# Reordering of the HGRN head tail and the opening projection, reduced-precision split of the bias-table product, and a different home for one attention output

A Trainium2 kernel in Tile, reviewed for correctness before it was run.

## The reference

~~~python
import math
import jax, jax.numpy as jnp
from jax import lax
import numpy as np
D_MODEL = 1024
BATCH = 1
SEQ = 256
DEPTH = 2
N_MIXERS = 2
N_A_LAYERS = (DEPTH + 1) // 2
N_B_LAYERS = DEPTH // 2
HGRN_EXPAND = 128
HGRN_HEADS = D_MODEL // HGRN_EXPAND
HGRN_FDIM = HGRN_HEADS * HGRN_EXPAND
HGRN_IDIM = D_MODEL // HGRN_HEADS
HGRN_CHUNK = 64
ATTN_HEADS = 8
ATTN_HEAD_DIM = D_MODEL // ATTN_HEADS
MOBA_BLOCK = 256
MOBA_TOPK = 3
MOBA_QCHUNK = 32
REL_BUCKETS = 32
REL_MAX_DISTANCE = 1024
D_FF = -(-(8 * D_MODEL) // (3 * 256)) * 256
RMS_EPS = 1e-6
kernel_name = "hgrn2_moba_interleaved_hybrid"
def rms_norm(x, g):
    xf = x.astype(jnp.float32)
    y = xf * lax.rsqrt(jnp.mean(xf * xf, axis=-1, keepdims=True) + RMS_EPS)
    return (y * g.astype(jnp.float32)).astype(x.dtype)
def t5_bucket(dist):
    n = jnp.maximum(dist, 0)
    max_exact = REL_BUCKETS // 2
    nf = jnp.maximum(n, max_exact).astype(jnp.float32)
    large = max_exact + (jnp.log(nf / max_exact) / math.log(REL_MAX_DISTANCE / max_exact)
                         * (REL_BUCKETS - max_exact)).astype(jnp.int32)
    large = jnp.minimum(large, REL_BUCKETS - 1)
    return jnp.where(n < max_exact, n, large)
def hgrn2_mixer(h, w_in, w_out, lb, out_norm):
    b_, s_, _ = h.shape
    f32 = jnp.float32
    proj = h @ w_in
    q, fz, inp, og = jnp.split(proj, [HGRN_FDIM, 2 * HGRN_FDIM, 2 * HGRN_FDIM + D_MODEL], axis=-1)
    q = jax.nn.silu(q.astype(f32))
    lbf = lb.astype(f32)
    f = lbf + (1.0 - lbf) * jax.nn.sigmoid(fz.astype(f32))
    k = 1.0 - f
    logf = jnp.log(f)
    nc = s_ // HGRN_CHUNK
    def to_chunks(t, d):
        return t.reshape(b_, nc, HGRN_CHUNK, HGRN_HEADS, d).transpose(1, 0, 3, 2, 4)
    qc = to_chunks(q, HGRN_EXPAND)
    kc = to_chunks(k, HGRN_EXPAND)
    gc = to_chunks(logf, HGRN_EXPAND)
    ic = to_chunks(inp.astype(f32), HGRN_IDIM)
    causal = jnp.tril(jnp.ones((HGRN_CHUNK, HGRN_CHUNK), dtype=bool))
    def step(state, xs):
        qb, kb, gb, ib = xs
        cum = jnp.cumsum(gb, axis=2)
        diff = cum[:, :, :, None, :] - cum[:, :, None, :, :]
        decay = jnp.exp(jnp.where(causal[:, :, None], diff, -jnp.inf))
        scores = jnp.einsum('bhtn,bhsn,bhtsn->bhts', qb, kb, decay)
        o = (jnp.einsum('bhts,bhsd->bhtd', scores, ib)
             + jnp.einsum('bhtn,bhnd->bhtd', qb * jnp.exp(cum), state))
        last = cum[:, :, -1:, :]
        state = (state * jnp.exp(last[:, :, 0, :, None])
                 + jnp.einsum('bhsn,bhsd->bhnd', kb * jnp.exp(last - cum), ib))
        return state, o
    s0 = jnp.zeros((b_, HGRN_HEADS, HGRN_EXPAND, HGRN_IDIM), f32)
    _, o = lax.scan(step, s0, (qc, kc, gc, ic))
    o = o.transpose(1, 0, 3, 2, 4).reshape(b_, s_, D_MODEL)
    o = rms_norm(o, out_norm) * jax.nn.sigmoid(og.astype(f32))
    return (o.astype(h.dtype) @ w_out).astype(h.dtype)
def moba_mixer(h, w_in, w_out, rel_table):
    b_, s_, _ = h.shape
    f32 = jnp.float32
    nh, dh = ATTN_HEADS, ATTN_HEAD_DIM
    q, k, v = jnp.split(h @ w_in, 3, axis=-1)
    heads = lambda t: t.reshape(b_, s_, nh, dh).transpose(0, 2, 1, 3)
    q, k, v = heads(q), heads(k), heads(v)
    nb = -(-s_ // MOBA_BLOCK)
    pad = nb * MOBA_BLOCK - s_
    kp = jnp.pad(k, ((0, 0), (0, 0), (0, pad), (0, 0)))
    vp = jnp.pad(v, ((0, 0), (0, 0), (0, pad), (0, 0)))
    kb = kp.reshape(b_, nh, nb, MOBA_BLOCK, dh)
    vb = vp.reshape(b_, nh, nb, MOBA_BLOCK, dh)
    kmean = jnp.mean(kb.astype(f32), axis=3)
    scale = dh ** -0.5
    nqc = s_ // MOBA_QCHUNK
    qch = q.reshape(b_, nh, nqc, MOBA_QCHUNK, dh).transpose(2, 0, 1, 3, 4)
    bi = jnp.arange(b_)[:, None, None, None]
    hi = jnp.arange(nh)[None, :, None, None]
    table_t = rel_table.T
    topk = min(MOBA_TOPK, nb)
    kk = topk * MOBA_BLOCK
    def chunk(args):
        c, qb = args
        q0 = c * MOBA_QCHUNK
        qpos = q0 + jnp.arange(MOBA_QCHUNK)
        j = q0 // MOBA_BLOCK
        gate = jnp.einsum('bhqd,bhnd->bhqn', qb.astype(f32), kmean)
        gate = jnp.where(jnp.arange(nb) < j, gate, -jnp.inf)
        _, sel = lax.top_k(gate, topk)
        sel_ok = jnp.arange(topk) < j
        ks = kb[bi, hi, sel]
        vs = vb[bi, hi, sel]
        s_sel = jnp.einsum('bhqd,bhqkpd->bhqkp', qb, ks).astype(f32) * scale
        kpos_sel = sel[..., None] * MOBA_BLOCK + jnp.arange(MOBA_BLOCK)
        bias_sel = table_t[hi[..., None], t5_bucket(qpos[:, None, None] - kpos_sel)]
        s_sel = jnp.where(sel_ok[:, None], s_sel + bias_sel.astype(f32), -jnp.inf)
        kown = lax.dynamic_slice_in_dim(kp, j * MOBA_BLOCK, MOBA_BLOCK, axis=2)
        vown = lax.dynamic_slice_in_dim(vp, j * MOBA_BLOCK, MOBA_BLOCK, axis=2)
        dist_own = qpos[:, None] - (j * MOBA_BLOCK + jnp.arange(MOBA_BLOCK))[None, :]
        bias_own = rel_table[t5_bucket(dist_own)].transpose(2, 0, 1).astype(f32)
        s_own = jnp.einsum('bhqd,bhpd->bhqp', qb, kown).astype(f32) * scale + bias_own
        s_own = jnp.where(dist_own >= 0, s_own, -jnp.inf)
        logits = jnp.concatenate([s_sel.reshape(b_, nh, MOBA_QCHUNK, kk), s_own], axis=-1)
        p = jax.nn.softmax(logits, axis=-1).astype(vb.dtype)
        p_sel = p[..., :kk].reshape(b_, nh, MOBA_QCHUNK, topk, MOBA_BLOCK)
        p_own = p[..., kk:]
        return (jnp.einsum('bhqkp,bhqkpd->bhqd', p_sel, vs)
                + jnp.einsum('bhqp,bhpd->bhqd', p_own, vown))
    o = lax.map(chunk, (jnp.arange(nqc), qch))
    o = o.transpose(1, 0, 3, 2, 4).reshape(b_, s_, D_MODEL)
    return (o @ w_out).astype(h.dtype)
def swiglu(h, w13, w2):
    g, u = jnp.split(h @ w13, 2, axis=-1)
    return ((jax.nn.silu(g) * u) @ w2).astype(h.dtype)
def setup_inputs(seed: int = 0) -> dict:
    key = jax.random.key(seed)
    ks = jax.random.split(key, 14)
    nrm = lambda k, shape, fan_in: jax.random.normal(k, shape, jnp.float32) * (fan_in ** -0.5)
    gain = lambda k, shape: 1.0 + 0.02 * jax.random.normal(k, shape, jnp.float32)
    return {
        "x": jax.random.normal(ks[0], (BATCH, SEQ, D_MODEL), jnp.float32),
        "norm_mix": gain(ks[1], (DEPTH, D_MODEL)),
        "norm_ffn": gain(ks[2], (DEPTH, D_MODEL)),
        "hgrn_w_in": nrm(ks[3], (N_A_LAYERS, D_MODEL, 2 * HGRN_FDIM + 2 * D_MODEL), D_MODEL),
        "hgrn_lb_logits": 1.0 + 0.1 * jax.random.normal(ks[4], (N_A_LAYERS + 1, HGRN_FDIM), jnp.float32),
        "hgrn_out_norm": gain(ks[5], (N_A_LAYERS, D_MODEL)),
        "hgrn_w_out": nrm(ks[6], (N_A_LAYERS, D_MODEL, D_MODEL), D_MODEL),
        "moba_w_in": nrm(ks[7], (N_B_LAYERS, D_MODEL, 3 * D_MODEL), D_MODEL),
        "moba_w_out": nrm(ks[8], (N_B_LAYERS, D_MODEL, D_MODEL), D_MODEL),
        "rel_bias_table": 0.5 * jax.random.normal(ks[9], (REL_BUCKETS, ATTN_HEADS), jnp.float32),
        "ffn_w13": nrm(ks[10], (DEPTH, D_MODEL, 2 * D_FF), D_MODEL),
        "ffn_w2": nrm(ks[11], (DEPTH, D_FF, D_MODEL), D_FF),
        "final_norm": gain(ks[12], (D_MODEL,)),
    }
def reference(x, norm_mix, norm_ffn, hgrn_w_in, hgrn_lb_logits, hgrn_out_norm, hgrn_w_out,
              moba_w_in, moba_w_out, rel_bias_table, ffn_w13, ffn_w2, final_norm):
    lb_all = jnp.cumsum(jax.nn.softmax(hgrn_lb_logits.astype(jnp.float32), axis=0), axis=0)[:N_A_LAYERS]
    h = x
    for layer in range(DEPTH):
        y = rms_norm(h, norm_mix[layer])
        idx = layer // N_MIXERS
        if layer % N_MIXERS == 0:
            y = hgrn2_mixer(y, hgrn_w_in[idx], hgrn_w_out[idx], lb_all[idx], hgrn_out_norm[idx])
        else:
            y = moba_mixer(y, moba_w_in[idx], moba_w_out[idx], rel_bias_table)
        h = h + y
        h = h + swiglu(rms_norm(h, norm_ffn[layer]), ffn_w13[layer], ffn_w2[layer])
    return rms_norm(h, final_norm)
_drawn_inputs = setup_inputs
def setup_inputs(seed=0):
    import zlib
    import numpy as np
    out = dict(_drawn_inputs(seed))
    spreads = {}
    factors = {'norm_mix': 3.82,
     'norm_ffn': 2.915,
     'hgrn_lb_logits': 6.041,
     'hgrn_out_norm': 4.554,
     'final_norm': 2.883}
    for name, (base, spread) in spreads.items():
        noise = np.random.default_rng([zlib.crc32(name.encode()), seed]).standard_normal(out[name].shape)
        drawn = base * np.exp(spread * noise) if base else spread * noise
        out[name] = __import__('jax').numpy.asarray(drawn.astype(out[name].dtype))
    for name, factor in factors.items():
        out[name] = (out[name] * factor).astype(out[name].dtype)
    return out
~~~

## The kernel before

This version passed the check below.

Parts that the change does not touch are left out, as marked.

~~~python
from contextlib import ExitStack
import concourse.bass as bass
import concourse.tile as tile
from concourse import mybir
from concourse._compat import with_exitstack
from concourse.masks import make_identity
FT = mybir.dt.float32
FR = mybir.dt.float32r
I32 = mybir.dt.int32
U8 = mybir.dt.uint8
AF = mybir.ActivationFunctionType
OP = mybir.AluOpType
P = 128
S = 256
D = 1024
DFF = 2816
NH = 8
KT = D // P
FTN = DFF // P
EPS = 1e-6
SCALE = float(P) ** -0.5
MASKED = -1.0e30
MAGIC = 0x5F3759DF
CHUNK = 1024
SUB = 1024
FIRST = (512, 512, 512, 512)
LEVELS = (1, 2, 4, 8, 16)
BUCKET_STARTS = tuple(range(17)) + (21, 27, 35, 46, 59, 77, 99, 128, 166, 216)
EARLY_HEADS = 2
HGRN_COLS = (D, 0, 3 * D)
def later_heads():
    for h in range(EARLY_HEADS, NH - 2):
        yield from ((h, what) for what in range(3))
    yield from ((h, what) for h in (NH - 2, NH - 1) for what in range(2))
    yield from ((h, 2) for h in (NH - 2, NH - 1))
def opening():
    wide = [(2 * D + 512 * n, 512) for n in range(2)]
    narrow = [(o + P * h, P) for h in range(EARLY_HEADS) for o in (D, 0, 3 * D)]
    plan, at = [], 0
    for k in range(KT - 2):
        todo = [list(wide), list(narrow)]
        while todo[0] or todo[1]:
            room = CHUNK - at
            some = todo[1] if todo[1] and (not todo[0] or room < 512 or (room < CHUNK and room % 512)) else todo[0]
            c, n = some.pop(0)
            plan.append(("hgrn_w_in", 0, k, c, n))
            at = (at + n) % CHUNK
    for c, n in narrow + wide:
        for k in (KT - 2, KT - 1):
            plan.append(("hgrn_w_in", 0, k, c, n))
    return plan
def weight_plan():
    plan = []
    def token_major(name, c0):
        for k in range(KT - 2):
            for nh in range(2):
                plan.append((name, 0, k, c0 + 512 * nh, 512))
        for nh in range(2):
            for k in (KT - 2, KT - 1):
                plan.append((name, 0, k, c0 + 512 * nh, 512))
    def column(name, layer, c0, ks=range(KT)):
        for k in ks:
            plan.append((name, layer, k, c0, P))
    def rows(name, layer, k):
        for j in range(KT):
            plan.append((name, layer, k, P * j, P))
    def last_rows(name, layer, nk):
        for j in range(KT):
# ... lines 69 to 110 left out
NCOLS = sum(p[4] for p in weight_plan())
NCHUNK = NCOLS // CHUNK
# ... lines 113 to 118 left out
class Ring:
    def __init__(self, make, bufs):
        self.make, self.bufs, self.past = make, bufs, []
    def new(self, held=False):
        b = Buf(self)
        b.held = held
# ... lines 125 to 127 left out
class Order:
    LAT = 130.0
    WINDOW = 450.0
    EARLY = 1500.0
# ... lines 132 to 138 left out
    def op(self, eng, cost, fn, reads=(), writes=(), alloc=(), due=0.0, nbytes=0, early=None):
# ... lines 140 to 152 left out
        for b in tuple(writes) + o.alloc:
            b.writers.append(o)
        self.wait[eng].append(o)
        return o
    def free_at(self, ring):
# ... lines 158 to 196 left out
    def pick(self, eng, limit):
# ... lines 198 to 204 left out
        return best
    def pump(self):
        moved = True
        while moved:
# ... lines 209 to 234 left out
    def written(self, *bufs):
# ... lines 236 to 245 left out
        self.need(cond)
    def main(self, cost, tiles=0.0):
        self.now += cost
        self.tile += tiles
    def flush(self):
        while any(self.wait.values()):
            self.pump()
            self.now += 25.0
def cv(n, fast=False):
    return ((n / 2 if fast else n) + 66) / 0.96
def ca(n, ptr=0):
    return n / 1.2 + 93 + 93 * ptr
def cg(n):
    return 150 + 2.1 * n
def ct(n):
    return 4 * max(n, P) / 2.4 + 3
MM = 109.2
@with_exitstack
def hybrid_trunk(ctx: ExitStack, tc: tile.TileContext, wts, xT, par, gfin, tab, onehot, masks, out):
    nc = tc.nc
    V, A, G, T = nc.vector, nc.scalar, nc.gpsimd, nc.tensor
    ctx.enter_context(tc.manual_schedule())
    sb = ctx.enter_context(tc.tile_pool(name="sb", bufs=1))
    ps = ctx.enter_context(tc.tile_pool(name="ps", bufs=4, space=bass.MemoryType.PSUM))
    dr = ctx.enter_context(tc.tile_pool(name="dr", bufs=1, space=bass.MemoryType.DRAM))
    od = Order()
    rings = {}
    def ring(tag, shape, bufs, dt=FT):
        if tag not in rings:
            rings[tag] = Ring(lambda: sb.tile(shape, dt, name=tag, tag=tag, bufs=bufs), bufs)
        return rings[tag]
    def walk(t, offset, *dims):
        a = t[:]
        return bass.AP(tensor=a.tensor, offset=a.offset + offset, ap=[a.ap[0], *[list(d) for d in dims]])
    def new(tag, shape, bufs=1, dt=FT, held=False):
        return ring(tag, shape, bufs, dt).new(held)
    def alias(tag, other, shape, dt=FT):
        o = rings[other]
        rings[tag] = Ring(lambda: sb.tile(shape, dt, name=tag, tag=other, bufs=o.bufs), o.bufs)
        rings[tag].past = o.past
    def lay_out():
        sb.tile([P, 96], FT, name="lead")
        for t in ("whi", "wlo"):
            ring(t, [P, SUB], NSUB, FR).make()
        sb.tile([P, 48], FT, name="gap")
# ... lines 291 to 296 left out
        sb.tile([P, 16], FT, name="gap2")
        for part in "hl":
            ring(f"z{part}", [P, S], 1, FR).make()
    def fixed(tag, shape, dt=FT):
        b = new(tag, shape, 1, dt)
        b.tile = b.ring.make()
        return b
    for g in "AB":
        rings["ps" + g] = Ring(lambda g=g: ps.tile([P, 512], FT, name="ps" + g, tag=g, bufs=4), 4)
    def bank(g, held=False):
        return rings["ps" + g].new(held)
    def main_bank(g):
# ... lines 309 to 320 left out
    RAW, NSUB = 6, 6
# ... lines 322 to 354 left out
    class Piece:
# ... lines 356 to 361 left out
        @property
        def lo(self):
            od.written(lo_b[self.i])
            return lo_b[self.i][:, self.c:self.c + self.n]
    keep = {"from": None}
    def piece(name, layer, k, c0, n):
# ... lines 368 to 377 left out
        return Piece(i, c, n)
    def free_subs(upto):
        for j in range(max(0, upto - 12), upto):
            if hi_b[j].held:
                hi_b[j].held = lo_b[j].held = False
                hi_b[j].readers.append(Mark(od.now))
                lo_b[j].readers.append(Mark(od.now))
    def mm(o, a, b, start=False, stop=False):
        T.matmul(o, a, b, start=start, stop=stop, skip_group_check=True)
    class X:
# ... lines 388 to 394 left out
        @property
        def lo(self):
            od.written(self.l)
            return self.l.tile
        def free(self):
            for b in (self.h, self.l):
                b.held = False
                b.readers.append(Mark(od.now))
    def across():
        return X("z", "", 1)
    def mm_w(o, w, x, start=False, stop=False):
        mm(o, w.hi, x.hi, start=start)
        od.main(MM)
# ... lines 408 to 411 left out
        od.pump()
    def mm_x(o, x, w, tt, start=False, stop=False, cost=2 * MM, tiles=2.0):
        c = slice(tt * P, tt * P + P)
        mm(o, x.hi[:, c], w.hi, start=start)
        od.main(cost, tiles / 3)
        mm(o, x.hi[:, c], w.lo)
        od.main(cost, tiles / 3)
        od.pump()
        mm(o, x.lo[:, c], w.hi, stop=stop)
        od.main(cost, tiles / 3)
        od.pump()
    warm = sb.tile([P, 1], FT, name="warm")
    V.memset(warm, 0.0)
    A.activation(warm, warm, AF.Copy)
    ones = sb.tile([P, 1], FT, name="ones")
    V.memset(ones, 1.0)
    mhalf = sb.tile([P, 2], FT, name="mhalf")
    V.memset(mhalf, -0.5)
    ident = sb.tile([P, P], FT, name="ident")
    make_identity(nc, ident)
    wb = main_bank("A")
    for _ in range(8):
        mm(wb[:, :P], ident, ident, start=True, stop=True)
    wb.held = False
    od.clock["A"] = 2900.0
    od.now = 1000.0
    pv = fixed("pv", [P, 8, KT])
    od.op("S", 60, lambda: A.dma_start(pv.tile, par), writes=[pv], nbytes=32768, due=-100)
    hT = sb.tile([P, KT, S], FT, name="hT")
    hb = [Buf(None) for _ in range(KT)]
    make_subs(4)
    for k0, k1 in ((0, 1), (1, 2), (2, 4), (4, 8)):
        od.op("S", 60, lambda k0=k0, k1=k1: nc.sync.dma_start(hT[:, k0:k1, :], xT[:, k0:k1, :]),
              writes=hb[k0:k1], nbytes=131072 * (k1 - k0), due=10 * k0 - 6)
    NMK = 2 * P + 64 * 2 * len(LEVELS)
    bt = new("bt", [P, NH * 3 * P])
    bt.tile = bt.ring.make()
    mk = fixed("mk", [P, NMK], U8)
    oh = fixed("oh", [33, 512])
    tb = fixed("tb", [33, NH])
    V.memset(tb[32:33, :], MASKED)
    def tables():
        od.op("S", 60, lambda: nc.sync.dma_start(mk.tile, masks), writes=[mk], nbytes=NMK * P, due=65)
        od.op("S", 60, lambda: nc.sync.dma_start(oh.tile, onehot), writes=[oh], nbytes=67584, due=100)
        od.op("S", 60, lambda: nc.sync.dma_start(tb[:32, :], tab), writes=[tb], nbytes=4000, due=100)
    gain = lambda i: pv[:, i, :]
    def split_x(x, k, g, due):
        hi, lo, h = x[k].h, x[k].l, hb[k]
        od.op("A", ca(S, 1), lambda: A.activation(hi.tile, hT[:, k, :], AF.Copy, scale=gain(g)[:, k:k + 1]),
              reads=[h, pv], alloc=[hi], due=due)
        od.op("V", 396, lambda: V.scalar_tensor_tensor(lo.tile, hT[:, k, :], gain(g)[:, k:k + 1], hi.tile.bitcast(FT),
                                                       op0=OP.mult, op1=OP.subtract),
              reads=[h, pv, hi], alloc=[lo], due=due + .1)
    class Stats:
        def __init__(self):
            self.acc = None
        def add(self, fn, n, bs, due):
            if self.acc is None:
                self.acc = a = new("sqacc", [P, 512], 2)
                od.op("A", ca(n), lambda: A.activation(a[:, :n], fn(), AF.Square), reads=bs, alloc=[a], due=due)
            else:
                a = self.acc
                s = new("sq", [P, 512], 2)
                od.op("A", ca(n), lambda: A.activation(s[:, :n], fn(), AF.Square), reads=bs, alloc=[s], due=due)
                od.op("V", cv(n), lambda: V.tensor_tensor(a[:, :n], a[:, :n], s[:, :n], op=OP.add),
                      reads=[s, a], writes=[a], due=due)
        def add_half(self, i, fn, bs, due):
            c = slice(i % 2 * S, i % 2 * S + S)
            if i % 2 == 0:
                self.part = new(*(("sqacc", [P, 512], 2) if self.acc is None else ("sq", [P, 512], 2)))
            s = self.part
            od.op("A", ca(S), lambda: A.activation(s[:, c], fn(), AF.Square), reads=bs if i % 2 == 0 else [*bs, s],
                  due=due, **(dict(alloc=[s]) if i % 2 == 0 else dict(writes=[s])))
            if i % 2 and self.acc is None:
                self.acc = s
            elif i % 2:
                a = self.acc
                od.op("V", cv(512), lambda: V.tensor_tensor(a.tile, a.tile, s.tile, op=OP.add), reads=[s, a], writes=[a],
                      due=due)
        def finish(self, g, due):
            a = self.acc
            b = bank(g)
            od.op("V", cv(S), lambda: V.tensor_tensor(a[:, :S], a[:, :S], a[:, S:], op=OP.add), reads=[a], writes=[a],
                  due=due)
            def sums():
                for tt in range(2):
                    mm(b[:, tt:tt + 1], a[:, tt * P:tt * P + P], ones, start=(tt == 0), stop=True)
            od.op("T", 430, sums, reads=[a], alloc=[b], due=due, early=700.0)
            v = new("nv", [P, 2], 2)
            od.op("V", 80, lambda: V.tensor_scalar(v.tile, b[:, :2], 1.0 / D, EPS, op0=OP.mult, op1=OP.add),
                  reads=[b], alloc=[v], due=due - 40)
            self.col = y = new("ny", [P, 2], 4)
# ... lines 504 to 570 left out
    for i in range(4):
        st0.add(lambda i=i: hT[:, 2 * i:2 * i + 2, :].rearrange("p j t -> p (j t)"), 512, hb[2 * i:2 * i + 2], 28 + 10 * i)
    st0.finish("A", 60)
    lbm, le, lb, oml = (fixed(n, [P, KT]) if n != "le" else fixed(n, [P, 2, KT]) for n in ("lbm", "le", "lb", "oml"))
    od.op("V", 80, lambda: V.tensor_tensor(lbm.tile, gain(5), gain(6), op=OP.max), reads=[pv], writes=[lbm], due=12)
    for i in range(2):
        od.op("V", 80, lambda i=i: V.tensor_tensor(le[:, i], gain(5 + i), lbm.tile, op=OP.subtract), reads=[lbm],
              writes=[le], due=12)
    od.op("A", 110, lambda: A.activation(le.tile, le.tile, AF.Exp), reads=[le], writes=[le], due=12)
    od.op("V", 80, lambda: V.tensor_tensor(lbm.tile, le[:, 0], le[:, 1], op=OP.add), reads=[le], writes=[lbm], due=30)
    od.op("V", 120, lambda: V.reciprocal(lbm.tile, lbm.tile), reads=[lbm], writes=[lbm], due=30)
    od.op("V", 80, lambda: V.tensor_tensor(lb.tile, le[:, 0], lbm.tile, op=OP.mult), reads=[le, lbm], writes=[lb], due=30)
    od.op("V", 80, lambda: V.tensor_scalar(oml.tile, lb.tile, -1.0, 1.0, op0=OP.mult, op1=OP.add), reads=[lb],
          writes=[oml], due=30)
    xs = {k: X("x", k) for k in range(KT)}
    def scaled_x(k):
        f = new("xsf", [P, S], 3)
        hi, lo = xs[k].h, xs[k].l
        due = 84 + 1.5 * k - od.tile
        od.op("V", 396, lambda: V.scalar_tensor_tensor(f.tile, hT[:, k, :], gain(0)[:, k:k + 1], st0.row.tile,
                                                       op0=OP.mult, op1=OP.mult), reads=[st0.row, hb[k]],
              alloc=[f], due=due)
        od.op("A", ca(S), lambda: A.activation(hi.tile, f.tile, AF.Copy), reads=[f], alloc=[hi], due=due)
        od.op("V", cv(S), lambda: V.tensor_tensor(lo.tile, f.tile, hi.tile.bitcast(FT), op=OP.subtract),
              reads=[f, hi], alloc=[lo], due=due)
    for k in range(KT):
        scaled_x(k)
    ii = new("ii", [P, 2, D])
    ii.tile = ii.ring.make()
    ii.ring.past.append(ii)
    def evac_i(nh, tt, b):
        od.op("A", ca(512, 1), lambda: A.activation(ii[:, tt, 512 * nh:512 * nh + 512], b[:, :], AF.Copy,
                                                    scale=st0.col[:, tt:tt + 1]),
              reads=[b, st0.col], writes=[ii], due=4)
    wides = {2 * D + 512 * n: [main_bank("B") for _ in range(2)] for n in range(2)}
    cols = [o + P * h for h in range(EARLY_HEADS) for o in (D, 0, 3 * D)]
    halves = [main_bank("A") for _ in range(len(cols) // 2)]
    spots = {c: (halves[i // 2], i % 2 * S) for i, c in enumerate(cols)}
    for i, (_, _, k, c, n) in enumerate(opening()[:-2 * (len(cols) + 2)]):
        if i == 32:
            tables()
        w = piece("hgrn_w_in", 0, k, c, n)
        if n == 512:
            for tt in range(2):
                mm_x(wides[c][tt][:, :], x0[k], w, tt, start=(k == 0))
        else:
            b, o = spots[c]
            mm_w(b[:, o:o + S], w, x0[k], start=(k == 0 and o == 0))
    cores = {}
    def finished(i):
        h, what = i // 3, i % 3
        b, o = spots[cols[i]]
        if what == 0:
            cores[h] = Core(h)
        v = View(b, o)
        (cores[h].forget, cores[h].query, cores[h].gate)[what](v)
    def close():
        for i, c in enumerate(cols):
            b, o = spots[c]
            for k in (KT - 2, KT - 1):
                mm_w(b[:, o:o + S], piece("hgrn_w_in", 0, k, c, P), x0[k], stop=(k == KT - 1))
            if o:
                wrote(b)
                finished(i - 1)
                finished(i)
                b.held = False
        for nh in range(2):
            c = 2 * D + 512 * nh
            keep["from"] = ws["sub"]
            w = [piece("hgrn_w_in", 0, k, c, 512) for k in (KT - 2, KT - 1)]
            for tt in range(2):
                b = wides[c][tt]
                for n, k in enumerate((KT - 2, KT - 1)):
                    mm_x(b[:, :], x0[k], w[n], tt, stop=(n == 1))
                wrote(b)
                evac_i(nh, tt, b)
                b.held = False
            keep["from"] = None
            free_subs(ws["sub"])
    pms = [fixed(f"pm{i}", [P, 3, P]) for i in range(2)]
    for t in pms:
        od.op("G", 300, lambda t=t: G.memset(t.tile, 0.0), writes=[t], due=0)
    us = {}
    sto = Stats()
    class View:
        def __init__(self, b, o):
            self.b, self.o = b, o
    def normed(h, b, due):
        if h >= EARLY_HEADS:
            return b, lambda: b[:, :S]
# ... lines 661 to 665 left out
    class Core:
# ... lines 667 to 674 left out
        def forget(self, b):
            h, f = self.h, self.f
            b, src = normed(h, b, 6)
            sg = new("sgf", [P, S], 2)
            od.op("A", ca(S), lambda: A.activation(sg.tile, src(), AF.Sigmoid), reads=[b], alloc=[sg], due=6)
            od.op("A", ca(S, 2), lambda: A.activation(f.tile, sg.tile, AF.Identity, scale=oml[:, h:h + 1],
                                                      bias=lb[:, h:h + 1]), reads=[sg, oml, lb], alloc=[f], due=6)
# ... lines 682 to 687 left out
            for m in (1, 2, 4, 8, 16, 32):
                a, t = self.tot[m], new(f"tot{2 * m}", [P, S // (2 * m)], 2)
                self.tot[2 * m] = t
                def prod(e, a=a, t=t):
                    v = a.tile.rearrange("p (b z) -> p b z", z=2)
                    e.tensor_tensor(t.tile, v[:, :, 0], v[:, :, 1], op=OP.mult)
                if m < 4:
                    od.op("V", cv(P // m), lambda prod=prod: prod(V), reads=[a], alloc=[t], due=7)
                else:
                    od.op("G", 120 + 6.6 * (P // m), lambda prod=prod: prod(G), reads=[a], alloc=[t], due=8)
        def query(self, b):
            f, t = self.f, self.t
            b, src = normed(self.h, b, 6)
            sg = new("sgq", [P, S], 3)
            self.plain = sg
            halves = lambda v: v.rearrange("p (a x) -> p a x", a=2)
            od.op("A", ca(S), lambda: A.activation(sg.tile, src(), AF.Sigmoid), reads=[b], alloc=[sg], due=6)
            od.op("V", cv(S), lambda: V.tensor_tensor(sg.tile, src(), sg.tile, op=OP.mult), reads=[b, sg], writes=[sg],
                  due=6)
            o = od.op("V", cv(S), lambda: V.tensor_tensor(walk(t.tile, 0, [384, 2], [1, P]), halves(sg.tile), halves(f.tile),
                                                          op=OP.mult), reads=[sg, f], writes=[t], due=7)
            o.deps.append(t.writers[0])
            for n, m in enumerate((1, 2, 4, 8, 16, 32, 64)):
                self.step(m, 9 + 3 * n)
            if self.h >= EARLY_HEADS:
                self.scores(30)
        def gate(self, b):
            so = self.so
            b, src = normed(self.h, b, 12)
            od.op("A", ca(S), lambda: A.activation(so.tile, src(), AF.Sigmoid), reads=[b], alloc=[so], due=12)
        def step(self, m, due):
            t, tot = self.t, self.tot[m]
            e = self.E[m]
            nb = 64 // m
            od.op("A", ca(P), lambda: A.activation(walk(e.tile, m, [-m, 2], [2 * m, nb], [1, m]),
                                                   walk(t.tile, P + m, [P - m, 2], [2 * m, nb], [1, m]), AF.Copy),
                  reads=[t], alloc=[e], due=due)
            o = od.op("A", ca(P), lambda: A.activation(e[:, P:].rearrange("p (a b x) -> p a b x", a=2, x=m),
                                                       walk(t.tile, m, [384 - m, 2], [2 * m, nb], [1, m]), AF.Copy),
                      reads=[t], writes=[e], due=due)
            o.deps.append(e.writers[0])
            if m < 64:
                v = lambda: walk(t.tile, m, [S - m, 2], [2 * m, 2 * nb], [1, m])
                od.op("V", 365, lambda: V.tensor_tensor(v(), v(), walk(tot.tile, 0, [1, 2], [2, 2 * nb], [0, m]),
                                                          op=OP.mult), reads=[t, tot], writes=[t], due=due)
            else:
                v = lambda: walk(t.tile, S, [P, 2], [1, 64])
                od.op("V", cv(P), lambda: V.tensor_tensor(v(), v(), walk(tot.tile, 1, [2, 2], [0, 64]), op=OP.mult),
                      reads=[t, tot], writes=[t], due=due)
        def scores(self, due):
            h, E, own, q, w = self.h, self.E, self.own, self.plain, self.t
            pm = pms[h % 2]
            moff = {m: 2 * P + P * i for i, m in enumerate(LEVELS)}
            def take(b, c, m):
                dst = walk(pm.tile.rearrange("p a t -> p (a t)"), m, [2 * P - m, 2], [2 * m, 64 // m], [1, m])
                shape = lambda t: t.rearrange("p (a b x) -> p a b x", a=2, x=m)
                V.copy_predicated(dst, shape(mk[:, moff[m]:moff[m] + P]), shape(b[:, c:c + P]))
            def level(b, c, m):
                mm(b[:, c:c + P], E[m][:, :P], E[m][:, P:], start=True, stop=True)
            late = 400.0 if h == NH - 1 else 3000.0
            b0, b1, b3 = bank("A"), bank("A"), bank("A")
            def small():
                for i in range(4):
                    level(b0, P * i, 1 << i)
            def middle():
                level(b1, 0, 16)
                level(b1, P, 32)
                for a in (0, P):
                    mm(b1[:, S + a:S + a + P], own[:, a:a + P], q[:, a:a + P], start=True, stop=True)
            def large():
                level(b3, 0, 64)
                mm(b3[:, P:2 * P], walk(w.tile, S, [1, P]), walk(w.tile, 384, [1, P]), start=True, stop=True)
            od.op("T", 890, small, reads=[E[1], E[2], E[4], E[8]], alloc=[b0], due=due, early=late)
            for i in range(4):
                od.op("V", 330, lambda i=i: take(b0, P * i, 1 << i), reads=[b0, mk], writes=[pm], due=due)
            od.op("T", 890, middle, reads=[E[16], E[32], own, q], alloc=[b1], due=due, early=late)
            od.op("V", 300, lambda: take(b1, 0, 16), reads=[b1, mk], writes=[pm], due=due)
            def blocks():
                for i, (r, a, c) in enumerate(((0, 0, 32), (64, 0, 96), (32, 2, 0), (96, 2, 64))):
                    A.activation(pm[r:r + 32, a, c:c + 32], b1[r:r + 32, P + 32 * i:P + 32 * i + 32], AF.Copy)
            od.op("A", 700, blocks, reads=[b1], writes=[pm], due=due)
            def diagonal():
                V.copy_predicated(pm[:, 0:3:2, :], mk[:, :2 * P].rearrange("p (a x) -> p a x", a=2),
                                  b1[:, S:].rearrange("p (a x) -> p a x", a=2))
            od.op("V", cv(S), diagonal, reads=[b1, mk], writes=[pm], due=due)
            od.op("T", 450, large, reads=[E[64], w], alloc=[b3], due=due, early=late)
            def far():
                A.activation(pm[0:64, 0, 64:], b3[0:64, :64], AF.Copy)
                A.activation(pm[64:, 2, :64], b3[64:, 64:P], AF.Copy)
                A.activation(pm[:, 1, :], b3[:, P:2 * P], AF.Copy)
            od.op("A", 600, far, reads=[b3], writes=[pm], due=due)
            b4 = bank("A")
            hs = slice(h * P, h * P + P)
            def values():
                mm(b4[:, :S], ii[:, 0, hs], pm[:, 0:2, :].rearrange("p a t -> p (a t)"), start=True)
                mm(b4[:, P:S], ii[:, 1, hs], pm[:, 2, :], stop=True)
            od.op("T", ct(S) + ct(P), values, reads=[ii, pm], alloc=[b4], due=due, early=late)
            self.b4 = b4
        def result(self):
# ... lines 787 to 793 left out
            sto.add_half(h, lambda: b4[:, :S], [b4], due)
            od.op("A", ca(S), lambda: A.activation(hi.tile, u.tile, AF.Copy), reads=[u], alloc=[hi], due=due)
            od.op("V", cv(S), lambda: V.tensor_tensor(lo.tile, u.tile, hi.tile.bitcast(FT), op=OP.subtract),
                  reads=[u, hi], alloc=[lo], due=due)
    close()
    for k in range(KT):
        x0[k].free()
    for h in range(EARLY_HEADS):
        cores[h].scores(12 + 4 * h)
        cores[h].result()
    for h, what in later_heads():
        b = feature_major("hgrn_w_in", 0, HGRN_COLS[what] + P * h, xs, "B")
        if what == 0:
            cores[h] = Core(h)
        (cores[h].forget, cores[h].query, cores[h].gate)[what](b)
        if what == 2:
            cores[h].result()
    for k in range(KT):
        xs[k].free()
    sto.finish("A", 40)
    ring("yt", [P, 2, S], 3)
    for n, m in enumerate((1, 2, 4, 8, 16, 32, 64)):
        alias(f"hh{n}", f"q{m}", [P, S], FR)
        alias(f"hl{n}", f"k{m}", [P, S], FR)
    alias("lg", "yt", [P, 512])
    alias("pt", "sq", [P, 512])
    x1 = {k: X("x", k) for k in range(KT)}
    st1 = Stats()
    banks = []
    for k in range(KT):
        out_rows("hgrn_w_out", 0, k, us, banks, KT, lambda i: residual(i, banks[i], x1, 2, st1, sto.row, 4 * i), "B")
    st1.finish("B", 30)
    REP = 16
    scr = dr.tile([P, 512], FT, name="scr")
    scr_b = Buf(None)
    e = rings["lg"].new()
    eb = bank("B")
    tbr = new("tbr", [33, P])
    od.op("A", ca(P), lambda: A.activation(tbr.tile.rearrange("b (h r) -> b h r", r=REP),
                                           tb.tile.unsqueeze(2).to_broadcast([33, NH, REP]), AF.Copy),
          reads=[tb], alloc=[tbr], due=80)
    od.op("T", ct(512), lambda: mm(eb[:, :], tbr.tile, oh.tile, start=True, stop=True), reads=[tbr, oh], alloc=[eb], due=80)
    od.op("A", ca(512), lambda: A.activation(e.tile, eb[:, :], AF.Copy), reads=[eb], alloc=[e], due=80)
    od.op("G", 1000, lambda: G.dma_start(scr, e.tile), reads=[e], writes=[scr_b], nbytes=262144, due=80)
    for a in range(P // REP):
        for c0, n, at, step in ((0, P, REP * a, 1), (P, S, S - 1 - REP * a, -1)):
            od.op("G", 1000, lambda a=a, c0=c0, n=n, at=at, step=step: G.dma_start(
                bt[REP * a:REP * a + REP, :].rearrange("p (h s) -> p h s", h=NH)[:, :, c0:c0 + n],
                bass.AP(tensor=scr.tensor, offset=scr.offset + at, ap=[[512 + step, REP], [REP * 512, NH], [1, n]])),
                reads=[scr_b], writes=[bt], nbytes=512 * n, due=90)
    def swiglu(layer, x, stats, gu, down):
        hs = {}
        def hidden(j, b):
            gs = new("sgq", [P, S], 3)
            sg = new("u", [P, S], 3)
            due = 6
            od.op("V", cv(S), lambda: V.tensor_tensor(gs.tile, b[:, :S], stats.row.tile, op=OP.mult),
                  reads=[b, stats.row], alloc=[gs], due=due)
            od.op("A", ca(S), lambda: A.activation(sg.tile, gs.tile, AF.Sigmoid), reads=[gs], alloc=[sg], due=due)
            od.op("V", cv(S), lambda: V.tensor_tensor(gs.tile, gs.tile, sg.tile, op=OP.mult), reads=[sg], writes=[gs], due=due)
            od.op("V", cv(S), lambda: V.tensor_tensor(sg.tile, b[:, S:], gs.tile, op=OP.mult), reads=[b, gs], writes=[sg],
                  due=due)
            x = across() if (layer, j) == (0, 0) else X("h", j % 7)
            hi, lo = x.h, x.l
            od.op("A", ca(S), lambda: A.activation(hi.tile, sg.tile, AF.Copy), reads=[sg], alloc=[hi], due=due + 6)
            od.op("V", cv(S), lambda: V.tensor_tensor(lo.tile, sg.tile, hi.tile.bitcast(FT), op=OP.subtract),
                  reads=[sg, hi], alloc=[lo], due=due + 6)
            hs[j] = x
        bk = [main_bank(gu) for _ in range(4)]
        for k in range(KT - 2):
            w = {}
            keep["from"] = ws["sub"]
            for j in range(4):
                for half in range(2):
                    w[j, half] = piece("ffn_w13", layer, k, half * DFF + P * j, P)
                    o = bk[j][:, half * S:half * S + S]
                    mm(o, w[j, half].hi, x[k].hi, start=(k == 0 and half == 0))
                    od.main(MM)
                    mm(o, w[j, half].lo, x[k].hi)
                    od.main(MM, .67)
# ... lines 874 to 905 left out
    acc = {}
    def down0(k, hs, last=False):
        if not acc:
            acc[0] = [main_bank("B") for _ in range(4)]
# ... lines 910 to 934 left out
    def attend(h, qb, kb):
# ... lines 936 to 955 left out
        def scores():
            mm(b[:, :P], q[:, :P], k[:, :P], start=True, stop=True)
            mm(b[:, P:384], qs[:, :P], kh.tile)
            mm(b[:, P:384], qs[:, P:], kh.tile)
            mm(b[:, P:384], qs[:, :P], kl.tile, stop=True)
        od.op("T", ct(P) + 3 * MM, scores, reads=[q, k, qs, kh, kl], alloc=[b], due=8)
        def logits():
            for tt, c, hc in parts:
                cut = lambda t: t.rearrange("p (c x) -> p c x", x=P)
                V.tensor_tensor_reduce(cut(lg(c)), cut(b[:, c]), bias[:, hc], 1.0, -3.0e38, OP.add, OP.max,
                                       mx[:, tt:tt + 1])
            V.tensor_scalar(mx.tile, mx.tile, -1.0, None, op0=OP.mult)
        od.op("V", cv(P) + cv(S) + 200, logits, reads=[b, bt], alloc=[lgb, mx], due=10)
        def exps():
            for tt, c, _ in parts:
                A.activation(lg(c), lg(c), AF.Exp, bias=mx[:, tt:tt + 1], accum_out=sm[:, tt:tt + 1])
        od.op("A", 1000, exps, reads=[lgb, mx], writes=[lgb], alloc=[sm], due=12)
        def norm():
            V.reciprocal(sm.tile, sm.tile)
            for tt, c, _ in parts:
                V.tensor_scalar(lg(c), lg(c), sm[:, tt:tt + 1], None, op0=OP.mult)
        od.op("V", 500, norm, reads=[lgb, sm], writes=[lgb], due=14)
        b2 = bank("B")
        def flip():
            for i in range(3):
                T.transpose(b2[:, i * P:i * P + P], lg(slice(i * P, i * P + P)), ident)
        od.op("T", 330, flip, reads=[lgb], alloc=[b2], due=16)
        od.op("A", ca(S), lambda: A.activation(ph.tile, b2[:, :S], AF.Copy), reads=[b2], alloc=[ph], due=18)
        od.op("A", ca(P), lambda: A.activation(pt(slice(0, P)), b2[:, S:384], AF.Copy), reads=[b2], alloc=[ptb], due=18)
        od.op("V", cv(S), lambda: V.tensor_tensor(pl.tile, b2[:, :S], ph.tile.bitcast(FT), op=OP.subtract),
              reads=[b2, ph], alloc=[pl], due=18)
        b3 = bank("B")
        def values():
            w = vsplit[h]
            mm(b3[:, :S], w[:, :P], ph.tile, start=True)
            mm(b3[:, :S], w[:, P:], ph.tile)
            mm(b3[:, :S], w[:, :P], pl.tile)
            mm(b3[:, P:S], vv[:, 1, hs], pt(slice(0, P)), stop=True)
        od.op("T", ct(P) + 3 * MM, values, reads=[vv, vsplit[h], ptb, ph, pl], alloc=[b3], due=20)
        ao[h] = X("x", h) if h else across()
        hi, lo = ao[h].h, ao[h].l
        od.op("A", ca(S), lambda: A.activation(hi.tile, b3[:, :S], AF.Copy), reads=[b3], alloc=[hi], due=22)
        od.op("V", cv(S), lambda: V.tensor_tensor(lo.tile, b3[:, :S], hi.tile.bitcast(FT), op=OP.subtract),
              reads=[b3, hi], alloc=[lo], due=22)
    for h in range(NH):
        qb = feature_major("moba_w_in", 0, P * h, x2, "A")
        kb = feature_major("moba_w_in", 0, D + P * h, x2, "A")
        attend(h, qb, kb)
    for k in range(KT):
        x2[k].free()
    x3 = {k: X("x", k) for k in range(KT)}
    st3 = Stats()
    banks3 = []
    for k in range(KT):
        out_rows("moba_w_out", 0, k, ao, banks3, KT, lambda i: residual(i, banks3[i], x3, 3, st3, None, 4 * i), "A")
    st3.finish("A", 40)
    gf = new("bt", None)
    gf.tile = bt.tile[:, :D]
    od.op("S", 60, lambda: A.dma_start(gf.tile, gfin.to_broadcast([P, D])), writes=[bt], nbytes=524288, due=60)
    ht = new("ii", [P, 2, D])
    def flip_h(tt, half):
        b = bank("A")
        def turn():
            for i in range(4):
                T.transpose(b[:, i * P:i * P + P], hT[:, 4 * half + i, tt * P:tt * P + P], ident)
        od.op("T", 450, turn, reads=hb, alloc=[b], due=24, early=7000.0 + 1500.0 * (2 * tt + half))
        al = dict(alloc=[ht]) if (tt, half) == (0, 0) else dict(writes=[ht])
        o = od.op("A", ca(512), lambda: A.activation(ht[:, tt, 512 * half:512 * half + 512], b[:, :], AF.Copy),
                  reads=[b], due=24 + tt + half, **al)
        if o.alloc == ():
            o.deps.append(ht.writers[0])
    for i in range(4):
        flip_h(i // 2, i % 2)
    acc1 = {}
    FIN = ((0, 0, 512), (1, 0, 512))
    class Final:
        def __init__(self, tt):
# ... lines 1033 to 1035 left out
            self.s = new("fs", [P, 3], 2)
        def part(self, i):
            nh, o, n = FIN[i]
            y, s, tt, b = self.y, self.s, self.tt, acc1[0][nh][self.tt]
# ... lines 1040 to 1052 left out
        def end(self):
# ... lines 1054 to 1066 left out
            for i, (nh, o, n) in enumerate(FIN):
# ... lines 1068 to 1075 left out
                od.op("S", 60, lambda c2=c2, e=(A, nc.sync)[i]: e.dma_start(out[tt * P:tt * P + P, c2], y[:, c2]),
                      reads=[y], nbytes=262144, due=due)
    def down1(k, hs, last=False):
        if k == 2:
            od.op("A", ca(D), lambda: A.activation(gf.tile, gf.tile, AF.Copy, scale=-(float(D) ** 0.5) / 2), reads=[bt],
# ... lines 1081 to 1108 left out
def _constants():
# ... lines 1110 to 1118 left out
    m = [np.tile(np.eye(P, dtype=np.float32), (1, 2))]
# ... lines 1120 to 1124 left out
def kernel(**inputs):
# ... lines 1126 to 1142 left out
    aps = [nc.dram_tensor(n, v.shape, mybir.dt.from_np(v.dtype), kind="ExternalInput").ap() for n, v in arrays.items()]
    aps.append(nc.dram_tensor("out_0_dram", (S, D), FT, kind="ExternalOutput").ap())
# ... lines 1145 to 1149 left out
~~~

## The change

The edit removes tensor-engine stalls at several points of the two-layer trunk. The last four HGRN heads now run all their forget and query projections before their gate projections, so gate matmuls fill the time while scores finish. The opening wide products issue the high-by-high terms first and the terms with low parts later, because the low parts arrive last. The relative-bias table is expanded by two float32r matmuls of a high/low split instead of one float32 matmul, and the spare buffer pair moves from attention head 0 to head 5.

~~~diff
--- before.py
+++ after.py
@@ -28,12 +28,12 @@
 BUCKET_STARTS = tuple(range(17)) + (21, 27, 35, 46, 59, 77, 99, 128, 166, 216)
 EARLY_HEADS = 2
 HGRN_COLS = (D, 0, 3 * D)
 def later_heads():
-    for h in range(EARLY_HEADS, NH - 2):
+    for h in range(EARLY_HEADS, NH - 4):
         yield from ((h, what) for what in range(3))
-    yield from ((h, what) for h in (NH - 2, NH - 1) for what in range(2))
-    yield from ((h, 2) for h in (NH - 2, NH - 1))
+    yield from ((h, what) for h in range(NH - 4, NH) for what in range(2))
+    yield from ((h, 2) for h in range(NH - 4, NH))
 def opening():
     wide = [(2 * D + 512 * n, 512) for n in range(2)]
     narrow = [(o + P * h, P) for h in range(EARLY_HEADS) for o in (D, 0, 3 * D)]
     plan, at = [], 0
@@ -447,8 +447,9 @@
     bt = new("bt", [P, NH * 3 * P])
     bt.tile = bt.ring.make()
     mk = fixed("mk", [P, NMK], U8)
     oh = fixed("oh", [33, 512])
+    ohr = fixed("ohr", [33, 512], FR)
     tb = fixed("tb", [33, NH])
     V.memset(tb[32:33, :], MASKED)
     def tables():
         od.op("S", 60, lambda: nc.sync.dma_start(mk.tile, masks), writes=[mk], nbytes=NMK * P, due=65)
@@ -458,11 +459,13 @@
     def split_x(x, k, g, due):
         hi, lo, h = x[k].h, x[k].l, hb[k]
         od.op("A", ca(S, 1), lambda: A.activation(hi.tile, hT[:, k, :], AF.Copy, scale=gain(g)[:, k:k + 1]),
               reads=[h, pv], alloc=[hi], due=due)
-        od.op("V", 396, lambda: V.scalar_tensor_tensor(lo.tile, hT[:, k, :], gain(g)[:, k:k + 1], hi.tile.bitcast(FT),
-                                                       op0=OP.mult, op1=OP.subtract),
-              reads=[h, pv, hi], alloc=[lo], due=due + .1)
+        o = od.op("V", 396, lambda: V.scalar_tensor_tensor(lo.tile, hT[:, k, :], gain(g)[:, k:k + 1], hi.tile.bitcast(FT),
+                                                           op0=OP.mult, op1=OP.subtract),
+                  reads=[h, pv, hi], alloc=[lo], due=due + .1)
+        if k == 0:
+            o.deps += hi_b[0].writers
     class Stats:
         def __init__(self):
             self.acc = None
         def add(self, fn, n, bs, due):
@@ -605,15 +608,34 @@
     wides = {2 * D + 512 * n: [main_bank("B") for _ in range(2)] for n in range(2)}
     cols = [o + P * h for h in range(EARLY_HEADS) for o in (D, 0, 3 * D)]
     halves = [main_bank("A") for _ in range(len(cols) // 2)]
     spots = {c: (halves[i // 2], i % 2 * S) for i, c in enumerate(cols)}
+    part = []
+    keep["from"] = 0
+    def mm_p(o, x, w, tt, start=False):
+        mm(o, x[:, tt * P:tt * P + P], w, start=start)
+        od.main(2 * MM, 2 / 3)
+        od.pump()
     for i, (_, _, k, c, n) in enumerate(opening()[:-2 * (len(cols) + 2)]):
         if i == 32:
             tables()
         w = piece("hgrn_w_in", 0, k, c, n)
         if n == 512:
-            for tt in range(2):
-                mm_x(wides[c][tt][:, :], x0[k], w, tt, start=(k == 0))
+            part.append((c, w))
+            if len(part) < (2 if k == 0 else 1):
+                continue
+            for c, w in part:
+                for tt in range(2):
+                    mm_p(wides[c][tt][:, :], x0[k].hi, w.hi, tt, start=(k == 0))
+                for tt in range(2):
+                    mm_p(wides[c][tt][:, :], x0[k].lo, w.hi, tt)
+            for c, w in part:
+                for tt in range(2):
+                    mm_p(wides[c][tt][:, :], x0[k].hi, w.lo, tt)
+            part.clear()
+            if k == 0:
+                keep["from"] = None
+                free_subs(ws["sub"])
         else:
             b, o = spots[c]
             mm_w(b[:, o:o + S], w, x0[k], start=(k == 0 and o == 0))
     cores = {}
@@ -712,10 +734,11 @@
             if self.h >= EARLY_HEADS:
                 self.scores(30)
         def gate(self, b):
             so = self.so
-            b, src = normed(self.h, b, 12)
-            od.op("A", ca(S), lambda: A.activation(so.tile, src(), AF.Sigmoid), reads=[b], alloc=[so], due=12)
+            due = 12 if self.h < NH - 4 else -40
+            b, src = normed(self.h, b, due)
+            od.op("A", ca(S), lambda: A.activation(so.tile, src(), AF.Sigmoid), reads=[b], alloc=[so], due=due)
         def step(self, m, due):
             t, tot = self.t, self.tot[m]
             e = self.E[m]
             nb = 64 // m
@@ -743,9 +766,9 @@
                 shape = lambda t: t.rearrange("p (a b x) -> p a b x", a=2, x=m)
                 V.copy_predicated(dst, shape(mk[:, moff[m]:moff[m] + P]), shape(b[:, c:c + P]))
             def level(b, c, m):
                 mm(b[:, c:c + P], E[m][:, :P], E[m][:, P:], start=True, stop=True)
-            late = 400.0 if h == NH - 1 else 3000.0
+            late = 1000.0 if h == NH - 1 else 3000.0
             b0, b1, b3 = bank("A"), bank("A"), bank("A")
             def small():
                 for i in range(4):
                     level(b0, P * i, 1 << i)
@@ -827,13 +850,20 @@
     scr = dr.tile([P, 512], FT, name="scr")
     scr_b = Buf(None)
     e = rings["lg"].new()
     eb = bank("B")
-    tbr = new("tbr", [33, P])
+    tbr, tbh, tbl = new("tbr", [33, P]), new("tbh", [33, P], 1, FR), new("tbl", [33, P], 1, FR)
     od.op("A", ca(P), lambda: A.activation(tbr.tile.rearrange("b (h r) -> b h r", r=REP),
                                            tb.tile.unsqueeze(2).to_broadcast([33, NH, REP]), AF.Copy),
           reads=[tb], alloc=[tbr], due=80)
-    od.op("T", ct(512), lambda: mm(eb[:, :], tbr.tile, oh.tile, start=True, stop=True), reads=[tbr, oh], alloc=[eb], due=80)
+    od.op("A", ca(512), lambda: A.activation(ohr.tile, oh.tile, AF.Copy), reads=[oh], writes=[ohr], due=80)
+    od.op("A", ca(P), lambda: A.activation(tbh.tile, tbr.tile, AF.Copy), reads=[tbr], alloc=[tbh], due=80)
+    od.op("V", cv(P), lambda: V.tensor_tensor(tbl.tile, tbr.tile, tbh.tile.bitcast(FT), op=OP.subtract), reads=[tbr, tbh],
+          alloc=[tbl], due=80)
+    def rows_of_table():
+        mm(eb[:, :], tbh.tile, ohr.tile, start=True)
+        mm(eb[:, :], tbl.tile, ohr.tile, stop=True)
+    od.op("T", 4 * MM, rows_of_table, reads=[tbh, tbl, ohr], alloc=[eb], due=80)
     od.op("A", ca(512), lambda: A.activation(e.tile, eb[:, :], AF.Copy), reads=[eb], alloc=[e], due=80)
     od.op("G", 1000, lambda: G.dma_start(scr, e.tile), reads=[e], writes=[scr_b], nbytes=262144, due=80)
     for a in range(P // REP):
         for c0, n, at, step in ((0, P, REP * a, 1), (P, S, S - 1 - REP * a, -1)):
@@ -991,9 +1021,9 @@
             mm(b3[:, :S], w[:, P:], ph.tile)
             mm(b3[:, :S], w[:, :P], pl.tile)
             mm(b3[:, P:S], vv[:, 1, hs], pt(slice(0, P)), stop=True)
         od.op("T", ct(P) + 3 * MM, values, reads=[vv, vsplit[h], ptb, ph, pl], alloc=[b3], due=20)
-        ao[h] = X("x", h) if h else across()
+        ao[h] = across() if h == 5 else X("x", h)
         hi, lo = ao[h].h, ao[h].l
         od.op("A", ca(S), lambda: A.activation(hi.tile, b3[:, :S], AF.Copy), reads=[b3], alloc=[hi], due=22)
         od.op("V", cv(S), lambda: V.tensor_tensor(lo.tile, b3[:, :S], hi.tile.bitcast(FT), op=OP.subtract),
               reads=[b3, hi], alloc=[lo], due=22)
~~~

## The check

The check is the build for the chip, then a run in the instruction-level simulator with its race detector on. The run must end, and the outputs must be finite and agree with the reference within bounds. The ways it can end:

A. it passes
B. a data race: two accesses to the same memory (SBUF, PSUM or DRAM) that nothing orders, a PSUM bank conflict among them
C. a semaphore race: a wait that different increments can meet, or an increment or clear that is not ordered with a wait and can change what the wait sees
D. deadlock or hang: instructions wait on each other for ever, whether the build finds the cycle, the simulator stops, or the run times out
E. NaN or inf turns up in an output or on the way
F. wrong values: finite, but they differ from the reference by more than the check allows
G. a read of memory that was never written or still holds another tile's data, or an access out of bounds
H. the build refuses the kernel: no space, an operand or instruction that the hardware rules do not allow, or a check of the builder such as low-precision accumulation
I. the chip stops the program with an error

## The review, before the run

**PSUM group "A" over the last four heads (least trust).** `later_heads` now defers the gates of heads 4 to 7.
- `values` writes `b4` as part of `query`, through `self.scores(30)`. Its readers appear only in `result()`, after that head's gate.
- Once head 7's query is registered, `b4` of heads 4, 5 and 6 can all be live, and "A" has `bufs=4`. Head 7 needs `b0`, `b1`, `b3` and `b4`, and 3 live + 1 leaves a single slot for them in turn.
- `b0` is freed by four `take` copies, `b1` by `take`, `blocks` and `diagonal`, and `b3` by `far`. None of these needs a gate.
- Their only other wait is `pm = pms[h % 2]`. Head 7 must follow `values` of head 5, which is queued two heads earlier with an earlier due. `b4` of head 7 then takes the fourth slot.
- Gate matmuls use `feature_major(..., "B")`, so result 4 can always run and release a slot. `sto.finish("A", 40)` comes after all results. Four deferred heads exactly fit; a fifth would not.
- One doubtful case is head 7 taking three slots before `values` of head 5 takes one. That would be a cycle, but the due order and the intervening projections make it unlikely.
- `free_at` is hidden. If it treats a `b4` without readers as free, the tensor queue stalls on a slot, but the transients still drain through V and A.

**Other rings in the tail.** `sgq` has three buffers, and head 7 reuses head 4's, whose last reader is `middle` of head 4. `so` is written and read in head order. `add_half` still sees heads in order, so its even/odd pairing holds. The `due = -40` and `late = 1000.0` changes affect order only.

**Weight order.** `later_heads` emits the same 18 pairs. Each is eight 128-wide pieces, or 1024 columns, so chunk boundaries and `NCOLS` do not move. The plan presumably shares the generator.

**Opening loop.**
- At k = 0, `opening()` gives the two 512-wide pieces first. The `continue` therefore holds exactly two pieces before any narrow one.
- `keep["from"] = 0` frees nothing. `free_subs(ws["sub"])` excludes the current sub.
- Each of the four `wides` banks gets one `start=True`, on its high-by-high product. Five accumulating products follow across the two token halves of each piece, so no start clears another group.
- For k ≥ 1 the list length is 1 and the same three products per half are issued. `close()` is unchanged.

**`split_x` dependency.** `o.deps += hi_b[0].writers` adds finished or independent weight-split ops. None of them depends on `x0`, so no cycle arises. Later calls with k = 0 see ops long complete.

**Bias table.**
- `ohr`, `tbh` and `tbl` are fully written over 33 partitions as FR before use, and `reads=[tbh, tbl, ohr]` orders the product.
- The one-hot is exact in float32r, and high plus low recovers nearly all of the table's precision.
- The masked row is -1e30. Its remainder is a small fraction of that, and both are finite. No entry becomes inf or NaN.
- The product is [33,128] by [33,512] into one bank, which is 512 fp32 columns and exactly the limit the Trainium skill's PSUM page gives. K = 33 in float32r is new among the visible matmuls, but starts at partition 0 with 128 output columns.

**SBUF space.** The additions are 2048 + 512 + 512 = 3072 bytes per partition, and nothing shrinks. The many aliases suggest a tight budget, and the hidden lines do not show the total against about 208 KiB.

**`ao` placement.** `across()` was last used by layer 0's first hidden tile, long consumed by then. Head 0 now uses `X("x", 0)` just as heads 1 to 7 used theirs. Readers go through `ao[k]`, so the move is transparent.

**Races.** All new accesses are on pool tiles whose order is tracked. The DRAM scratch path is untouched.

Chances: A 79%, B 2%, C 1%, D 6%, E 1%, F 2%, G 2%, H 6%, I 1%.

Forecast: A.

## The result

The version passed the check. It also gave the right result on a Trainium2 chip.

## Which parts matter

Each of these was run through the same check:

- the change without its part at lines 32 to 35 (from `for h in range(EARLY_HEADS, NH - 2):`) of the kernel before: passed the check
- the change without its part at lines 609 to 615 (from `for i, (_, _, k, c, n) in enumerate(opening()[:-2 * (len(cols) + 2)]):`) of the kernel before: passed the check
- the change without its part at lines 835 to 995 (from `od.op("T", ct(512), lambda: mm(eb[:, :], tbr.tile, oh.tile, start=True`) of the kernel before: passed the check

## Why

**Opening products.** At k = 0, `opening()` yields the two 512-wide pieces first: `room` is 1024, then 512, so both come from `todo[0]`. The loop holds them with `if len(part) < (2 if k == 0 else 1):`.

Each of the four `wides` banks then gets three products. The first issued is `x0[k].hi` by `w.hi`, and it alone carries `start=(k == 0)`. The low-activation and low-weight products follow without a start, so they add.

By the Trainium skill's page "PSUM — Partial Sum Buffer", a first matmul clears the written bits of its whole bank and overwrites its output. By the same page, a start put on the `w.lo` product, issued last, would discard the two earlier terms at k = 0 (not run).

**Weight slots in the opening.** `keep["from"] = 0` is undone by `keep["from"] = None` and `free_subs(ws["sub"])` once the two wide pieces of k = 0 are done, before its narrow ones. The loop covers 6 × 1792 = 10752 columns, which is 12.5 subs against `NSUB` = 6. A hold left set could therefore run out of slots (not run; `piece` is left out).

**Deferred gates.** `later_heads` now leaves four heads waiting for their gates. `b4` is written by `values`, and its printed reader sits in `result()`, called after the gate. Four live `b4` banks are all of group "A", which has `bufs=4`.

What gets out of this is the line `feature_major("hgrn_w_in", 0, HGRN_COLS[what] + P * h, xs, "B")`. A gate needs no bank of group "A", and for these heads `normed` returns `b` itself. So a gate can run while "A" is full, and the result that follows releases a `b4`. Had the gates used "A", they could have waited for banks held by `b4` tiles that are released by results issued after those gates (not run).

`pm = pms[h % 2]` makes head 7 reuse head 5's tile. `values` lists `pm` in its reads and each `take` lists it in its writes, so the reuse is ordered.

**Bias table.** `rows_of_table` lists `reads=[tbh, tbl, ohr]`, and all three are written over the full 33 rows beforehand. The first product starts the bank and the second adds. The output is 512 fp32 columns, exactly one bank.

`tbl` is the remainder of `tbr` minus the rounded `tbh`, so the pair restores most of what rounding drops. Without the `tbl` product the bias would keep only what float32r keeps (not run). With `ohr` missing from the reads, they would no longer tie the matmul to the copy that fills it (not run).

**Other places.** `o.deps += hi_b[0].writers` adds a dependency in `Order` on the ops that write the high part of the first weight sub. The new tiles take 2048 + 512 + 512 bytes per partition, and the build accepted them.

**What the runs decide.** The change passes without lines 32 to 35, without 609 to 615, and without 835 to 995. None of these three parts is therefore needed to make the others correct. The last range reaches from the table product to `ao[h]`, so both homes of the single "z" pair work.

**What stays open.** No run shows a failure, so none confirms which line is the safeguard. How `Order.pick` and `free_at` choose an op is left out, and so is the buffer count of the "x" rings. The attention outputs other than head 5's take their buffers from those rings while `x2`, apparently in the same rings, is freed only after the head loop. The changed `due` and `late` values, the added dependency and the SBUF total were not tested apart.

## On a chip

The version also gave the right result on a Trainium2 chip, so the pass is confirmed there once. The Trainium skill's page "PSUM — Partial Sum Buffer" says that two engines meeting in one bank and quadrant raise an error or give wrong data without any stall, and one run covers only the timings it met. How the simulator's float32r rounding compares with the chip's is not shown.

## The review in hindsight

The forecast was right. The deciding step was "Gate matmuls use `feature_major(..., "B")`, so result 4 can always run and release a slot", which answers the most dangerous place with a printed line, as far as it can be answered with `free_at` and `pick` left out.

The review then contradicts that step. It says of head 7 taking three slots early, "That would be a cycle", and of the deferred heads, "a fifth would not". By its own line a gate on "B" still lets a result free a `b4`, so where an earlier head's `b4` already holds the remaining slot, the printed lines point to a stall, unless the waiting product is written ahead of that gate on the tensor engine.

"Five accumulating products follow across the two token halves of each piece" is a miscount. A piece has six products; at k = 0 two carry the start, so four accumulate, two per bank. The conclusion about the starts stands.

The `ao` move was called "transparent" because readers go through `ao[k]`, beside the remark that heads 1 to 7 already used `X("x", h)`, a fair analogy, but without asking what else holds the "x" rings. `x2[k].free()` comes only after the head loop, so the ring depth matters. That depth is in lines left out, so it could have been named as open.

## What to carry to other kernels

When work is deferred so that more results wait in a shared pool, count the buffers held at the worst moment and check that the step which releases them takes nothing from that pool. When the products of an accumulation group are reordered, check that the start flag moves to whichever product is now issued first in each bank, because a later start discards the earlier terms. Runs that each leave one part out and all pass show that, in that check, the rest does not need the part left out; they do not show what keeps each one safe.
